# A change to a kernel

A Trainium2 kernel in Tile. Each change is traced through the code before it is run; then its result is given, and at the end why.

## The inputs

From the reference program:

~~~python
D_MODEL = 2048
BATCH = 1
SEQ = 256
DEPTH = 2
N_MIXERS = 2
N_GDN_LAYERS = (DEPTH + 1) // 2
N_DSA_LAYERS = DEPTH // 2
GDN_QK_HEADS = 16
GDN_V_HEADS = 32
GDN_DK = 128
GDN_DV = 128
GDN_CONV = 4
GDN_CHUNK = 64
GDN_QK_W = GDN_QK_HEADS * GDN_DK
GDN_V_W = GDN_V_HEADS * GDN_DV
GDN_IN_W = 2 * GDN_QK_W + 2 * GDN_V_W + 2 * GDN_V_HEADS
DSA_HEADS = 16
DSA_KV_HEADS = 4
DSA_GROUP = DSA_HEADS // DSA_KV_HEADS
DSA_DH = 128
IDX_HEADS = 16
IDX_DIM = 128
TOPK_MAX = 256
Q_BLOCK = 128
DSA_IN_W = DSA_HEADS * DSA_DH + 2 * DSA_KV_HEADS * DSA_DH + IDX_HEADS * IDX_DIM + IDX_DIM + IDX_HEADS
N_BUCKETS = 32
MAX_DISTANCE = 128
D_FF = 5120
FFN_CONV = 3
PLE_DIM = 256
DN_ALPHA = (2.0 * DEPTH) ** 0.25
DN_BETA = (8.0 * DEPTH) ** -0.25
LN_EPS = 1e-5
RMS_EPS = 1e-6
kernel_name = "hybrid_gdn_dsa_convglu_deepnorm"
~~~

The reference program's inputs, by name, type and shape:

~~~text
x: float32 [1, 256, 2048]
p: float32 [2, 1, 256, 256]
gdn_w_in: float32 [1, 2048, 12352]
gdn_conv_w: float32 [1, 4, 8192]
gdn_a_log: float32 [1, 32]
gdn_dt_bias: float32 [1, 32]
gdn_norm_g: float32 [1, 128]
gdn_w_o: float32 [1, 4096, 2048]
dsa_w_in: float32 [1, 2048, 5264]
dsa_kidx_ln_g: float32 [1, 128]
dsa_kidx_ln_b: float32 [1, 128]
dsa_w_o: float32 [1, 2048, 2048]
rel_bias: float32 [32, 16]
ln1_g: float32 [2, 2048]
ln1_b: float32 [2, 2048]
ffn_w_gate: float32 [2, 2048, 5120]
ffn_w_up: float32 [2, 2048, 5120]
ffn_conv_w: float32 [2, 3, 5120]
ffn_w_down: float32 [2, 5120, 2048]
ln2_g: float32 [2, 2048]
ln2_b: float32 [2, 2048]
ple_w_proj: float32 [2, 256, 2048]
ple_w_gate: float32 [2, 2048, 2048]
~~~

## The kernel

This version passes the check below. Parts that the changes do not touch are left out, as marked.

~~~python
import itertools
import math
from contextlib import ExitStack
import numpy as np
import concourse.bass as bass
from concourse import mybir
F32 = mybir.dt.float32
F32R = mybir.dt.float32r
I32 = mybir.dt.int32
AF = mybir.ActivationFunctionType
ALU = mybir.AluOpType
PSUM = bass.MemoryType.PSUM
DRAM = bass.MemoryType.DRAM
P = 128
S = 256
# ... lines 16 to 45 left out
    large = 16 + (np.log(f / np.float32(16)) / np.float32(math.log(8.0)) * np.float32(16)).astype(np.int32)
    b = np.where(d < 16, d, np.minimum(large, 31))
    return c, (np.arange(32)[:, None] == b[None, :]).astype(np.float32)
def bcast(ap, n, axis):
    dims = [list(x) for x in ap.ap]
    dims.insert(axis, [0, n])
    return bass.AP(tensor=ap.tensor, offset=ap.offset, ap=dims)
class Trunk:
    def __init__(self, nc, tc, ctx, t):
        self.low_last = False
        self.nc, self.tc, self.t = nc, tc, t
        pool = lambda **k: ctx.enter_context(tc.tile_pool(**k))
        self.const = pool(name="const", bufs=1)
        self.hl = pool(name="hl", bufs=3)
        self.xtp = pool(name="xtp", bufs=1)
# ... lines 61 to 67 stand in the diff
        cst = self.cst = self.cp.tile([P, C_CMIN - P], F32, tag="cst", name="cst")
        self.tri = cst[:, C_TRI - P:C_TRI - P + P]
        self.xinit = cst[:, C_XINIT - P:C_XINIT - P + 256]
        self.ones = cst[:, C_ONES - P:C_ONES - P + P]
        self.rep = cst[:, C_REP - P:C_REP - P + P]
# ... lines 73 to 86 stand in the diff
        if key in self.ready:
            return self.ready.pop(key)
        nc = self.nc
        shape = [P, nk, sum(n for _, n in cols)]
        raw = self.wp.tile(shape, F32, tag="raw", name="raw")
        o = 0
        for c0, n in cols:
            nc.sync.dma_start(out=raw[:, :, o:o + n],
                              in_=src[rows:rows + nk * P, c0:c0 + n].rearrange("(k p) n -> p k n", p=P))
            o += n
        hi, lo = own or (self.hl.tile(shape, F32R, tag=k, name=k) for k in ("hi", "lo"))
        with self.tc.high_priority(offset=W_AHEAD):
            act = nc.scalar.activation(hi, raw, AF.Copy)
            ins = nc.vector.tensor_tensor(lo, raw, hi.bitcast(F32), op=ALU.subtract)
        if self.first:
            for y, to in zip((act, ins), self.first):
                self.after(y, to)
            self.first = ()
        self.split_by = act, ins
        return hi, lo
    def early(self, *args, own=None):
        src, rows, nk, *cols = args
        self.ready[src.tensor.name, src.offset, rows, tuple(cols)] = self.weights(*args, own=own)
    def gemm_t_steps(self, src, c0, n, x, done, kt=KT):
        nc = self.nc
# ... lines 112 to 118 stand in the diff
                turns = ("lo", "hi") if k0 and self.low_last else ("hi", "lo")
                self.low_last = turns[1] == "lo"
                for part in turns:
                    stop = part == turns[1]
                    for k in range(nk):
                        last = stop and k0 + k == kt - 1
                        for (o, m), q in zip(nt, ps):
                            if part == "hi":
                                ins = nc.tensor.matmul(q[:m, :], hi[:, k, o:o + m],
                                                       x[:, k0 + k].rearrange("p a b -> p (a b)"),
                                                       start=k0 + k == 0, stop=last)
                            else:
                                ins = nc.tensor.matmul(q[:m, S:], lo[:, k, o:o + m], x[:, k0 + k, 0, :],
                                                       start=False, stop=last)
                        self.tail = self.recent = ins
                        if k == nk - 1 or (part == "hi" and k % 2):
                            next(self.inter, None)
                if k0 + nk < kt:
                    yield
            for (o, m), q in zip(nt, ps):
                done((c - c0 + o) // P, q[:m, :])
            yield
    def gemm_steps(self, src, c0, n, x, kt, done, also=(), end=1, held=None, pin=False):
# ... lines 142 to 148 stand in the diff
            last = group[-1] == starts[-1]
            parts = []
            for k0 in group:
                m = min(nk, kt - k0)
                hi, lo = self.weights(src, k0 * P, m, *cols)
                parts += [(k0 + k, hi[:, k, :], lo[:, k, :]) for k in range(m)]
            if last and held is not None:
                held()
            behind = self.last if last and (pin or held is not None) else None
            for halves in ((0,), (1,)) if last else (range(2),):
                for k, hi, lo in parts:
                    for a in halves:
                        xh, xl = (x(k)[:, j, a * P:(a + 1) * P] for j in range(2))
                        ins = nc.tensor.matmul(ps[a][:, :n], xh, hi, start=k == 0, stop=False)
                        if behind is not None:
                            self.after(ins, behind)
                        self.before = self.recent = nc.tensor.matmul(ps[a][:, :n], xl, hi, start=False, stop=False)
                    next(self.inter, None)
                for k, hi, lo in parts:
                    for a in halves:
                        self.last = self.recent = nc.tensor.matmul(ps[a][:, :n], x(k)[:, 0, a * P:(a + 1) * P], lo,
# ... lines 170 to 173 left out
            yield
    def parted(self, pool, name, n):
        a = self.big.tile([P, 32, 2, S], F32R, tag="big", name=name + "A")
        b = pool.tile([P, n - 32, 2, S], F32R, tag=name + "B", name=name + "B") if n > 32 else None
# ... lines 178 to 187 left out
    def fold(self, pool, out, ps):
        nc = self.nc
        m = ps.shape[0]
        t = pool.tile([P, S], F32, tag="fold", name="fold", bufs=2)
        nc.scalar.activation(t[:m], ps[:, S:], AF.Copy)
        nc.vector.tensor_tensor(out, ps[:, :S], t[:m], op=ALU.add)
    def split(self, hi, lo, src):
        return (self.nc.scalar.activation(hi, src, AF.Copy),
                self.nc.vector.tensor_tensor(lo, src, hi.bitcast(F32), op=ALU.subtract))
    def to_xT(self, xT, x, a, k0, to=None):
        ps = self.sp.tile([P, 4, P], F32, tag="sp", name="t_ps")
        for k in range(4):
            self.turned = self.nc.tensor.transpose(ps[:, k], x[:, k * P:(k + 1) * P], self.ident)
            if to is not None:
                self.after(self.turned, to)
        return self.split(xT[:, k0:k0 + 4, 0, a * P:(a + 1) * P], xT[:, k0:k0 + 4, 1, a * P:(a + 1) * P], ps)
    def rows(self, pool, src, n, tag, bufs=1, start=None):
        r = pool.tile([P, n], F32, tag=tag, name=tag, bufs=bufs)
        ins = self.nc.gpsimd.dma_start(out=r, in_=bass.AP(tensor=src.tensor, offset=src.offset, ap=[[0, P], [1, n]]))
        if start is not None:
            self.after(ins, start, sync=True)
        return r
    def residual(self, xb, ps, st):
        self.nc.vector.scalar_tensor_tensor(xb, xb, ALPHA, ps, op0=ALU.mult, op1=ALU.add)
# ... lines 212 to 218 left out
    def rsqrt(self, pool, z, n):
# ... lines 220 to 226 left out
        for _ in range(3):
# ... lines 228 to 231 left out
    def scale_of(self, pool, st, a):
# ... lines 233 to 241 left out
        for _ in range(3):
# ... lines 243 to 247 left out
    def layer_norm(self, pool, g, b, gb, copies):
        nc, x, xT = self.nc, self.x, self.xT
        (_, r0, nm0), (m1, r1, _) = self.scales
        with self.tc.high_priority():
            parts, lows, pieces = [], [], []
            for k0, n in ((0, 2), (2, 2), (4, 4), (8, 4), (12, 4)):
                x0 = x[:, 0, k0 * P:(k0 + n) * P]
                pieces.append(nc.scalar.activation(x0, x0, AF.Identity, scale=r0, bias=nm0))
            for k0 in range(0, KT, 2):
                n = 2 if k0 < 4 else 0 if k0 % 4 else 4
                if n:
                    x1 = x[:, 1, k0 * P:(k0 + n) * P]
                    ins = nc.vector.tensor_scalar(x1, x1, m1, r1, op0=ALU.subtract, op1=ALU.mult)
                    if k0 >= 4:
                        self.after(pieces[k0 // 4 + 1], parts[k0 // 4 - 1])
                        self.after(ins, lows[k0 // 4 - 1])
                ps = self.sp.tile([P, 2, S], F32, tag="bk" if k0 % 4 else "sp", name="n_ps")
                for k in range(2):
                    for a in range(2):
                        ins = nc.tensor.transpose(ps[:, k, a * P:(a + 1) * P],
                                                  x[:, a, (k0 + k) * P:(k0 + k + 1) * P], self.ident)
                        self.after(ins, self.last if k0 else self.before)
                xb = pool.tile([P, 2, S], F32, tag="xb", name="xb", bufs=2)
                for k in range(2):
                    gk, bk = gb[:, k0 + k:k0 + k + 1], gb[:, KT + k0 + k:KT + k0 + k + 1]
                    if k0 or not k:
                        ins = nc.scalar.activation(xb[:, k], ps[:, k], AF.Identity, scale=gk, bias=bk)
                        if k0 < 4 and not k:
                            self.after(copies[k0 // 2], ins)
                    else:
                        nc.vector.tensor_scalar(xb[:, k], ps[:, k], gk, bk, op0=ALU.mult, op1=ALU.add)
                parts.append(ins)
                for k in range(2) if not k0 else (slice(0, 2),):
                    hi, lo = (xT[:, k0:k0 + 2, j][:, k] for j in range(2))
                    nc.vector.tensor_copy(hi, xb[:, k])
                    low = nc.vector.tensor_tensor(lo, xb[:, k], hi.bitcast(F32), op=ALU.subtract)
                lows.append(low)
                if k0 == 2:
                    for y, to in zip(self.split_by, (ins, low)):
                        self.after(y, to)
        def affine(pool, nb, start, bufs=1):
# ... lines 289 to 296 left out
    def gdn_gates(self, pool, w, gk):
        nc, t = self.nc, self.t
        ab, dt, al, gr = w[:64, 0:S], w[:, 256:288], w[:, 288:320], w[:64, 320:448]
# ... lines 300 to 303 left out
        self.after(nc.scalar.activation(al, al, AF.Exp), self.halves[0])
        yield
        ps = self.sp.tile([P, 2, 64], F32, tag="sp", name="ab_ps")
# ... lines 307 to 312 left out
        nc.scalar.activation(e, e, AF.Exp, scale=-1.0)
# ... lines 314 to 325 left out
        nc.scalar.activation(self.beta, ps[:, :, 32:64], AF.Exp, scale=-1.0)
        nc.vector.tensor_scalar(self.beta, self.beta, 1.0, None, op0=ALU.add)
        nc.vector.reciprocal(self.beta, self.beta)
        self.gc = gk.tile([P, 2, 32], F32, tag="gc", name="gc")
        self.ngc = gk.tile([P, 2, 32], F32, tag="ngc", name="ngc")
        self.gout = gk.tile([P, 32], F32, tag="go", name="go")
        g64 = g.rearrange("p a h -> p (a h)")
        pc = self.sp.tile([P, 256], F32, tag="sp", name="gc_ps")
        nc.tensor.matmul(pc[:, 0:64], self.tri, g64, start=True, stop=True)
        nc.tensor.matmul(pc[:, 64:96], self.ones, g[:, 0], start=True, stop=True)
        nc.tensor.matmul(pc[:64, 128:256], g64, self.tri, start=True, stop=True)
        nc.vector.tensor_copy(self.gc.rearrange("p a h -> p (a h)"), pc[:, 0:64])
        nc.vector.tensor_scalar(self.ngc, self.gc, -1.0, None, op0=ALU.mult)
        nc.vector.tensor_tensor(self.gout, pc[:, 64:96], self.gc[:, 0], op=ALU.subtract)
        nc.vector.tensor_copy(gr, pc[:64, 128:256])
        self.grow = self.dr.tile([64, P], F32, tag="grow", name="grow", bufs=1)
        nc.gpsimd.dma_start(out=self.grow, in_=gr)
    def gdn(self, ahead):
        nc, tc, t = self.nc, self.tc, self.t
        oT = self.oT = self.big.tile([P, 32, 2, S], F32R, tag="big", name="oT")
# ... lines 346 to 352 stand in the diff
                k0 = 4 * nb
                if not nb:
                    src, shape = t["gdn_w_in"], [P, 4, 256]
                    raw = self.wp.tile(shape, F32, tag="raw", name="raw")
                    tiles = [self.hl.tile(shape, F32R, tag=k, name=k) for k in ("hi", "lo")]
                    self.ready[src.tensor.name, src.offset, 0, ((2048, 256),)] = tiles
                for k in (0, 2):
                    nc.sync.dma_start(out=xs[nb][:, k:k + 2], in_=t["x_t"][:, k0 + k:k0 + k + 2])
                    if not nb:
                        nc.sync.dma_start(out=raw[:, k:k + 2], in_=src[k * P:(k + 2) * P, 2048:2304].rearrange(
                            "(k p) n -> p k n", p=P))
                for k in (0, 2):
                    hi, lo = (self.xT[:, k0 + k:k0 + k + 2, j] for j in range(2))
                    self.halves = self.split(hi, lo, xs[nb][:, k:k + 2])
                    if not nb:
                        self.split(*(x[:, k:k + 2] for x in tiles), raw[:, k:k + 2])
                later = {0: [(w[:, 256 + 32 * i:288 + 32 * i], bass.AP(tensor=t[k].tensor, offset=t[k].offset,
                                                                       ap=[[0, P], [1, 32]]))
                             for i, k in enumerate(("gdn_dt_bias", "gdn_a_log"))],
# ... lines 372 to 374 left out
                for out, src in later:
                    self.after(nc.gpsimd.dma_start(out=out, in_=src), self.halves[0], sync=True)
# ... lines 377 to 379 left out
    def gdn_groups(self, pool, gk, cw, ng, oT, load, gates, ahead):
# ... lines 381 to 384 left out
        LB = pool.tile([P, 2, 6, P], F32, tag="LB", name="LB")
        nc.gpsimd.memset(LB, 0.0)
        pair = lambda c, b: (0, 3, 5)[c] + b - c - 1
        pads = [pool.tile([P, 3 + S], F32, tag=f"pd{i}", name=f"pd{i}") for i in range(2)]
        for pd in pads:
            nc.gpsimd.memset(pd[:, 0:3], 0.0)
        h4 = range(4)
        pause = lambda n: itertools.repeat(None, n)
        five = lambda ap: ap.rearrange("p (j r) t -> p j r t", r=2)
        def conv(n0, out):
            def done(n, ps):
                pd = pads[n % 2]
                self.fold(pool, pd[:, 3:], ps)
                ac = pool.tile([P, S], F32, tag="ac", name="ac", bufs=2)
                w = cw[:, :, n0 + n]
                nc.scalar.activation(ac, pd[:, 3:], AF.Identity, scale=w[:, 3:4])
                for k in (2, 1, 0):
                    nc.vector.scalar_tensor_tensor(ac, pd[:, k:k + S], w[:, k:k + 1], ac, op0=ALU.mult, op1=ALU.add)
                o = out(n)
                block = lambda a: ac[:, a * P:(a + 1) * P].rearrange("p (b i) -> p b i", b=4)
                for o, c in zip(o, (block(0), block(1))) if isinstance(o, list) else ((o, ac),):
# ... lines 406 to 454 stand in the diff
                def tile(n):
                    if not n:
                        s[x] = pool.tile([P, 2, S], F32, tag=x, name=x)
                    return s[x][:, n]
                return tile
            steps = (self.gemm_t_steps(w_in, 2048 + 256 * g, 256, self.xT, conv(16 + 2 * g, out("k"))),
                     self.gemm_t_steps(w_in, 256 * g, 256, self.xT, conv(2 * g, out("q"))))
            if not g:
                for nb in range(4):
                    load(nb)
                    if nb:
                        next(steps[1])
                    self.first = self.halves
                    next(steps[0])
                next(steps[1])
                next(gates)
            for i, x in enumerate(steps):
                for j, _ in enumerate(x):
# ... lines 473 to 475 left out
        def gram(k, y, pin=True):
            p1 = self.sp.tile([P, 2, S], F32, tag="sp", name="g1_ps")
            p2 = self.sp.tile([P, 2, P], F32, tag="sp", name="g2_ps")
            for j in range(2):
                for ins in (nc.tensor.matmul(p1[:, j], k[:, j, 0:P], y[:, j], start=True, stop=True),
                            nc.tensor.matmul(p2[:, j], k[:, j, P:S], y[:, j, P:S], start=True, stop=True)):
                    if pin:
                        self.behind(ins)
            return p1, p2
        def sums(s):
            g = s["g"]
            small = lambda tag, *shape: pool.tile([P, *shape], F32, tag=tag, name=tag, bufs=2)
            ss, ik = small("ss", 4), small("ik", 4)
            s["gram"] = gram(s["k"], s["k"], g > 0)
            for a, ps in enumerate(s["gram"]):
                for h in range(2):
                    d = pool.tile([P, P], F32, tag="sqs", name="dg")
                    nc.vector.scalar_tensor_tensor(d, ps[:, h, 0:P], 1.0, self.ident, op0=ALU.mult, op1=ALU.mult,
                                                   accum_out=ss[:, 2 * h + a:2 * h + a + 1])
            yield
            c, x8 = s["c"], s["x8"] = small("c", 2, 2, 2), small("x8", 2, 8)
            nc.vector.tensor_scalar(ss, ss, 4 * RMS_EPS, None, op0=ALU.add)
            rk = self.rsqrt(pool, ss, 4)
            nc.vector.tensor_tensor(ik, rk, rk, op=ALU.mult)
            jar = lambda ap: bcast(ap.rearrange("p (j a) -> p a j", a=2), 2, 3)
            beta = self.beta[:, :, 4 * g:4 * g + 4].rearrange("p a (j r) -> p a j r", r=2)
            nc.vector.tensor_tensor(c, beta, jar(ik), op=ALU.mult)
            flat = lambda ap: ap.rearrange("p a j r -> p (a j r)")
            nc.vector.tensor_scalar(x8[:, 1], flat(c), -1.0, None, op0=ALU.mult)
# ... lines 505 to 530 stand in the diff
            for h in range(2):
                for a in range(2):
                    self.behind(nc.tensor.matmul(pss[:, 2 * h + a:][:, 0:1], s["sq"][:, h, a * P:(a + 1) * P],
                                                 self.ones[:, 0:1], start=True, stop=True))
            ps8 = self.sp.tile([P, 16, 4], F32, tag="sp", name="s8_ps")
            self.behind(nc.tensor.matmul(ps8.rearrange("p e h -> p (e h)"), self.rep, s["xm"].rearrange("p b e -> p (b e)"),
                                         start=True, stop=True))
            xh = pool.tile([P, 16, 4], F32, tag="xm", name="xh")
            nc.vector.tensor_tensor(xh, ps8, bcast(self.blk, 16, 1), op=ALU.mult)
            s8 = s["s8"] = pool.tile([P, 4, 2, 2], F32, tag="s8", name="s8", bufs=2)
            nc.vector.tensor_reduce(s8.rearrange("p b q a -> p (b q a)"), xh, axis=mybir.AxisListType.X, op=ALU.add)
# ... lines 542 to 551 stand in the diff
            nc.vector.tensor_tensor(five(s["qo"]), bcast(p1[:, :, P:S], 2, 2), five(s["qo"]), op=ALU.mult)
            yield from pause(3)
            nc.vector.tensor_tensor(five(s["n21"]), bcast(rr, 2, 2), five(s["n21"]), op=ALU.mult)
        def substitute(s):
            ld = s["ld"]
            xi = pool.tile([P, 8, 32], F32, tag="xi", name="xi")
            tmp = pool.tile([P, 8, 32], F32, tag="xt", name="xt")
            nc.gpsimd.tensor_copy(xi, self.xinit.rearrange("p (c j) -> p c j", c=8))
            for i in range(31):
                w, m = 31 - i, i // 4 + 1
                nc.gpsimd.tensor_tensor(tmp[:, :m, :w], bcast(ld[:, i + 1:, i], m, 1),
                                        xi[:, :m, i:i + 1].to_broadcast([P, m, w]), op=ALU.mult)
                nc.gpsimd.tensor_tensor(xi[:, :m, i + 1:], xi[:, :m, i + 1:], tmp[:, :m, :w], op=ALU.subtract)
            tt = s["tt"] = self.dr.tile([8, 4, 8, 4, 32], F32, tag="tt", name="tt")
            for e in range(4):
                nc.gpsimd.dma_start(out=tt[:, :, :, e].rearrange("q b c j -> (q b) c j"), in_=xi[32 * e:32 * e + 32])
        def inverses(s):
            for h in h4:
                nc.gpsimd.dma_start(out=pm[32 * h:32 * h + 32, :, :, 32 * h:32 * h + 32].rearrange("p a b j -> p (a b) j"),
# ... lines 571 to 577 stand in the diff
            steps = self.gemm_t_steps(w_in, 4096 + 512 * g, 512, self.xT,
                                      conv(32 + 4 * g, lambda n: [x[:, :, n] for x in v]))
            if not g:
                next(steps)
                next(gates, None)
# ... lines 583 to 591 stand in the diff
            self.go_(steps)
            def turn(a):
                vs = pool.tile([P, 4, P], F32, tag="vs", name="vs")
                ps = self.sp.tile([P, 4, P], F32, tag="bk" if a else "sp", name="v_ps")
                for b in range(4):
                    self.behind(nc.tensor.transpose(ps[:, b], v[a][:, b].rearrange("p h i -> p (h i)"), self.ident))
                for b in range(4):
                    nc.scalar.activation(vs[:, b], ps[:, b], AF.Identity, scale=s["s8"][:, b, 0, a:a + 1])
                s["vs"] = vs
# ... lines 601 to 607 stand in the diff
            for j, _ in enumerate(self.gemm_steps(w_in, 8192 + 512 * s["g"], 512, lambda k: self.xT[:, k], KT, done)):
                if rest:
                    rest.pop(0)()
        def solve(s):
            u = s["u"] = pool.tile([P, 2, 4, P], F32, tag="u", name="u")
            bank = lambda name: self.sp.tile([P, P], F32, tag="bk", name=name)
            for a in range(2):
                if a:
                    ps = self.sp.tile([P, 4, 4, 32], F32, tag="bk", name="x_ps")
                    for h in h4:
                        self.behind(nc.tensor.matmul(ps[:, :, h], u[:, 0, h],
                                                     s["n21"][:, h].rearrange("p (b i) -> p b i", b=4),
                                                     start=True, stop=True))
                    with self.tc.high_priority():
                        nc.vector.scalar_tensor_tensor(s["v1"], ps, -2.0, s["v1"], op0=ALU.mult, op1=ALU.add)
                    yield from pause(2)
                    s["turn"](1)
                    yield from pause(2)
                y = pool.tile([P, 4, P], F32, tag="y", name="ys", bufs=2)
                for b in range(4):
                    r = s["vs"][:, b]
                    if b:
                        ps = bank("l_ps")
                        for c in range(b):
                            self.behind(nc.tensor.matmul(ps, LB[:, a, pair(c, b)], y[:, c], start=not c, stop=c == b - 1))
# ... lines 633 to 636 left out
                        yield from pause(2)
                    ps = bank("y_ps")
                    self.behind(nc.tensor.matmul(ps, pm[:, a, b], r, start=True, stop=True))
# ... lines 640 to 644 left out
                    yield from pause(2)
                yield
        def outputs(s):
            g, u = s["g"], s["u"]
            ss = pool.tile([P, 2, 2, 2], F32, tag="oss", name="oss", bufs=2)
            f = pool.tile([P, 2, 2, 2], F32, tag="of", name="of", bufs=2)
            parts = []
            for a in range(2):
                ps = self.sp.tile([P, 4, P], F32, tag="bk", name="o_ps")
                for h in h4:
                    if a:
                        self.behind(nc.tensor.matmul(ps[:, h], s["qo"][:, h], u[:, 0, h], start=True, stop=False))
                    self.behind(nc.tensor.matmul(ps[:, h], s["qd"][:, a, h], u[:, a, h], start=not a, stop=True))
# ... lines 658 to 663 left out
                yield from pause(2)
            fa = self.rsqrt(pool, f.rearrange("p a j r -> p (a j r)"), 8)
            def gate(a):
                ot = pool.tile([P, 4, P], F32, tag="y", name="ot", bufs=2)
                for h in h4:
                    ins = nc.vector.scalar_tensor_tensor(ot[:, h], parts[a][:, h], fa[:, 4 * a + h:4 * a + h + 1],
                                                         s["zs"][:, a, h * P:(h + 1) * P], op0=ALU.mult, op1=ALU.mult)
                def turn():
                    ps = self.sp.tile([P, 4, P], F32, tag="bk", name="ot_ps")
                    for h in h4:
                        t = self.behind(nc.tensor.transpose(ps[:, h], ot[:, h], self.ident))
                        if not h:
                            self.after(t, ins, sync=True)
                    hi = oT[:, 4 * g:4 * g + 4, 0, a * P:(a + 1) * P]
                    lo = oT[:, 4 * g:4 * g + 4, 1, a * P:(a + 1) * P]
                    nc.scalar.activation(hi, ps, AF.Identity, scale=ng)
                    nc.vector.scalar_tensor_tensor(lo, ps, ng, hi.bitcast(F32), op0=ALU.mult, op1=ALU.subtract)
                return turn
            rest.extend([gate(a) for a in range(2)])
        def finish(s, n):
            steps = [itertools.chain(pause(0 if s["g"] else 4), solve(s), outputs(s))]
            if n is not None:
                steps.append(itertools.chain(pause(8), mixes(n)))
            while steps:
# ... lines 688 to 694 stand in the diff
        rest, s = [], keys(0)
        for g in range(8):
            turn = values(s)
            if g < 7:
                if not g:
                    zgate(s, [])
                    self.inter = itertools.chain(pause(3), mixes(s))
                n = keys(g + 1)
                flush()
                inverses(s)
                rest[:0] = turn + [lambda: None]
                self.inter = front(n)
# ... lines 707 to 716 stand in the diff
            if g < 7:
                substitute(n)
                self.inter = finish(s, n)
                s = n
        self.inter = finish(s, None)
        ahead(4, ())
        flush()
        ahead(3, ())
        for turn in rest:
            turn()
    BLOCKS = ((0, 512), (512, 512), (1024, 512), (1536, 512))
    def project_steps(self, src, h, kt, i, **how):
        c, n = self.BLOCKS[i]
        def done(a, ps):
            self.residual(self.x[:, a, c:c + n], ps, self.st[:, a, i])
# ... lines 732 to 734 left out
    def project(self, pool, src, h, kt, g, b, cols, prepare, lead, side=1, begun=None):
        nc, blocks = self.nc, self.BLOCKS
        self.st = pool.tile([P, 2, len(blocks), 6], F32, tag="st", name="st")
# ... lines 738 to 742 left out
        fetch, fill = prepare()
        for i in range(side, len(blocks) - 1):
            self.go_(steps(i))
        fetch()
# ... lines 747 to 749 left out
        last = steps(len(blocks) - 1, end=2, held=held)
        for _ in range(kt // 2 - 2):
# ... lines 752 to 754 left out
        late = self.split_by
        with self.tc.high_priority():
            copies = fill()[-2:]
        self.split_by = late
        return self.layer_norm(pool, g, b, gb, copies)
    def ffn(self, i, affine):
        nc, tc, t = self.nc, self.tc, self.t
        with tc.tile_pool(name="hp", bufs=1) as hp, tc.tile_pool(name="fp", bufs=1) as pool:
# ... lines 763 to 766 left out
            pads = [pool.tile([P, 2 + S], F32, tag=f"fpd{i}", name=f"fpd{i}") for i in range(2)]
            for pd in pads:
                nc.gpsimd.memset(pd[:, 0:2], 0.0)
            def gate(n, ps):
                pd = pads[n % 2]
                self.fold(pool, pd[:, 2:], ps)
                ac = gates[n] = pool.tile([P, S], F32, tag="fac", name="fac", bufs=3)
                nc.scalar.activation(ac, pd[:, 2:], AF.Identity, scale=cw[:, 2, n:n + 1])
                for k in (1, 0):
                    nc.vector.scalar_tensor_tensor(ac, pd[:, k:k + S], cw[:, k, n:n + 1], ac,
                                                   op0=ALU.mult, op1=ALU.add)
                self.mark = nc.scalar.activation(ac, ac, AF.Silu)
            def up(n, ps):
                h = pool.tile([P, S], F32, tag="fh", name="fh", bufs=2)
# ... lines 781 to 800 left out
    def prepare(self, i, pool):
# ... lines 802 to 807 left out
        pT = pool.tile([P, 2, 2, S], F32R, tag="pT", name="pT")
        self.split(pT[:, :, 0], pT[:, :, 1], pt)
        left = [0, 1, 2, 3]
        def fetch():
            for j in range(2):
                own = [self.xT[:, k:k + 2].rearrange("p k a s -> p k (a s)") for k in (8 + 4 * j, 10 + 4 * j)]
                self.early(t["ple_w_proj"][i], 0, 2, (left[j] * 512, 512), own=own)
        def fill():
            ins = []
            for _ in range(2):
                nb = left.pop(0)
                self.gemm(t["ple_w_proj"][i], nb * 512, 512, lambda k: pT[:, k], 2, lambda a, ps: ins.append(
                    nc.scalar.activation(pw[:, a, nb * 512:(nb + 1) * 512], ps, AF.Copy)), pin=True)
            return ins
        self.fill = fetch, fill
        return self.fill
    def ple(self, i, affine, xT=None, out=None):
        nc, tc, t, x = self.nc, self.tc, self.t, self.x
        rest = []
        def turn():
            if rest:
                rest.pop(0)()
        with tc.tile_pool(name="pp", bufs=1) as pool:
# ... lines 831 to 846 left out
            for j in range(7):
                for a, g in enumerate(steps[:2]):
# ... lines 849 to 857 left out
            for i, g in enumerate(steps[2:]):
                for j, _ in enumerate(g):
                    if 0 < j < 7:
                        turn()
# ... lines 862 to 867 left out
        return turn
    def distances(self, pool):
# ... lines 870 to 874 left out
        yield
        ps = self.sp.tile([16, NR], F32, tag="sp", name="f_ps")
        nc.tensor.matmul(ps, rb, oh, start=True, stop=True)
        fs = pool.tile([16, NR], F32, tag="xb", name="fs", bufs=2)
        nc.vector.tensor_copy(fs, ps)
        fd = self.dr.tile([16, NR], F32, tag="fd", name="fd", bufs=1)
        nc.gpsimd.dma_start(out=fd, in_=fs)
        R = 16 * NR
        fx = self.fx = self.dr.tile([P, R + 1], F32, tag="fx", name="fx", bufs=1)
        for o in range(0, R, R // 8):
            yield
            ins = nc.gpsimd.dma_start(out=fx[:, o:o + R // 8], in_=bass.AP(tensor=fd.tensor, offset=fd.offset + o,
                                                                           ap=[[0, P], [1, R // 8]]))
            self.after(ins, self.mark, sync=True)
    def dsa(self, pool, xT, oT, rest):
        nc, tc, t = self.nc, self.tc, self.t
        w_in = t["dsa_w_in"]
        span = (P, S)
# ... lines 893 to 896 left out
        kiT = pool.tile([P, S], F32, tag="kiT", name="kiT")
# ... lines 898 to 903 left out
        def keys():
# ... lines 905 to 912 left out
            for a in range(2):
                y = ki[:, a, :P]
                nc.vector.scalar_tensor_tensor(y, y, mv[:, a, 0:1], g, op0=ALU.subtract, op1=ALU.mult)
                nc.vector.scalar_tensor_tensor(y, y, r[:, a:a + 1], b, op0=ALU.mult, op1=ALU.add)
            nc.vector.tensor_scalar(wi, ki[:, :, P:], 1.0 / (4.0 * math.sqrt(128.0)), None, op0=ALU.mult)
        def turn():
# ... lines 919 to 924 left out
        def spaced(steps):
            for j, _ in enumerate(steps):
# ... lines 927 to 933 left out
        def index(h, ps):
            qi = pool.tile([P, S], F32, tag="qi", name="qi", bufs=2)
# ... lines 936 to 940 left out
        def score(h, qi):
            p2 = self.sp.tile([P, 3 * P], F32, tag="sp", name="sc_ps")
            parts = (p2[:, 0:P], p2[:, P:])
            for a in range(2):
                self.after(nc.tensor.matmul(parts[a], qi[:, a * P:(a + 1) * P], kiT[:, :span[a]],
                                            start=True, stop=True), self.tail)
            rl = pool.tile([P, 3 * P], F32, tag="rl", name="rl", bufs=2)
            self.mark = nc.scalar.activation(rl, p2, AF.Relu)
            for a, r in enumerate((rl[:, 0:P], rl[:, P:])):
# ... lines 950 to 956 left out
        for _ in range(2):
# ... lines 958 to 961 left out
        bias = [pool.tile([P, 16, span[a]], F32, tag=f"bias{a}", name=f"bias{a}") for a in range(2)]
        def scores(n, ps):
            index(n + 2, ps)
            if n < 8:
                a, h = n // 4, n % 4 * 4
                ins = nc.gpsimd.dma_start(out=bias[a][:, h:h + 4],
                                          in_=bass.AP(tensor=fx.tensor, offset=fx.offset + 255 - P * a + NR * h,
                                                      ap=[[R, P], [NR, 4], [1, span[a]]]))
                self.after(ins, self.mark, sync=True)
# ... lines 971 to 973 left out
        for _ in range(6):
            next(rows)
        turn()
# ... lines 977 to 981 left out
        for a in range(2):
# ... lines 983 to 991 left out
            for h in range(16):
                nc.gpsimd.tensor_tensor(bias[a][:, h], bias[a][:, h], sc[a], op=ALU.add)
        kT = pool.tile([P, 4, S], F32, tag="kT", name="kT")
        self.gemm_t(w_in, 2048, 512, xT, lambda n, ps: self.fold(pool, kT[:, n], ps))
        def attend(h, ps):
            j = h // 4
            q = pool.tile([P, S], F32, tag="qq", name="qq", bufs=2)
# ... lines 999 to 1005 left out
            for a in range(2):
                nc.vector.scalar_tensor_tensor(pr[:, sl[a]], lg[:, sl[a]], 128.0 ** -0.5, bias[a][:, h],
                                               op0=ALU.mult, op1=ALU.add)
                nc.vector.tensor_reduce(sm[:, a:a + 1], pr[:, sl[a]], axis=mybir.AxisListType.X, op=ALU.max, negate=True)
                nc.scalar.activation(pr[:, sl[a]], pr[:, sl[a]], AF.Exp, bias=sm[:, a:a + 1], accum_out=sm[:, 2 + a:3 + a])
# ... lines 1011 to 1014 left out
            def turn():
                tp = self.sp.tile([P, 3, P], F32, tag="bk", name="tp_ps")
                for m in range(3):
                    self.after(nc.tensor.transpose(tp[:, m], pr[:, m * P:(m + 1) * P], self.ident), self.tail)
                nc.scalar.activation(pT, tp, AF.Copy)
            def mix():
                po = self.sp.tile([P, S], F32, tag="bk", name="po_ps")
                vs = [v[:, a, j * P:(j + 1) * P] for a in range(2)]
                self.after(nc.tensor.matmul(po[:, 0:P], vs[0], pT[:, 0], start=True, stop=True), self.tail)
# ... lines 1024 to 1026 left out
            due.append([2, turn])
# ... lines 1028 to 1031 left out
    def run(self, out):
# ... lines 1033 to 1049 left out
        big = self.big.tile([P, 32, 2, S], F32R, tag="big", name="xT2")
# ... lines 1051 to 1067 left out
def kernel(**inputs):
    import concourse.bacc as bacc
    import concourse.tile as tile
    from concourse.bass_utils import run_bass_kernel_spmd
# ... lines 1072 to 1077 left out
    host["x_t"] = np.ascontiguousarray(host["x"].reshape(S, KT, P).transpose(2, 1, 0))
    host["conv_t"] = np.ascontiguousarray(host["gdn_conv_w"].reshape(4, 64, P).transpose(2, 0, 1))
    host["fconv_t"] = np.ascontiguousarray(host.pop("ffn_conv_w").reshape(2, 3, D_FF // P, P).transpose(0, 3, 1, 2))
    host["p_t"] = np.ascontiguousarray(host.pop("p").reshape(2, S, 2, P).transpose(0, 3, 2, 1))
    for n in ("ln1", "ln2"):
        host[f"{n}_t"] = np.ascontiguousarray(
            np.stack([host[f"{n}_{k}"].reshape(2, KT, P) for k in "gb"], 1).transpose(0, 3, 1, 2).reshape(2, P, 2 * KT))
# ... lines 1085 to 1089 left out
    out = nc.dram_tensor("out_0", (1, S, D), F32, kind="ExternalOutput").ap()
# ... lines 1091 to 1094 left out
~~~

## The check

Each version is built for the chip and then run in the instruction-level simulator with its race detector on. The run must end, and the outputs must be finite and agree with the reference within bounds. A version can fail by a data race, a semaphore race, a deadlock, NaN or inf, wrong values, a read of memory that it has not written, or a refusal by the build. The simulator fills memory that was never written with NaN and refuses most reads of bytes that still belong to an earlier tile. Tile gives a tile its slot at its first write; tiles of one tag take their slots in the order in which the code first writes them, while other ready work may be reordered; a deadlock over slots is found when the kernel is built.

## Change 1, to the kernel above

~~~diff
--- before.py
+++ after.py
@@ -61,7 +61,7 @@
         self.big = pool(name="big", bufs=1)
         self.cp = pool(name="cp", bufs=1, side="right")
         self.wp = pool(name="wp", bufs=4, side="right")
-        self.mm = pool(name="mm", bufs=4, space=PSUM)
+        self.mm = pool(name="mm", bufs=2, space=PSUM)
         self.sp = pool(name="sp", bufs=2, space=PSUM)
         self.dr = pool(name="dr", bufs=2, space=DRAM)
         self.ident = self.const.tile([P, P], F32, tag="ident", name="ident")
@@ -73,14 +73,17 @@
         self.blk = cst[:, C_BLK - P:C_BLK - P + 4]
         self.qmin = cst[:, C_QMIN - P:C_QMIN - P + P]
         self.xT = self.xtp.tile([P, KT, 2, S], F32R, tag="xT", name="xT")
-        self.loose = False
+        self.turn = 0
         self.first, self.ready, self.inter = (), {}, iter(())
     def after(self, ins, to, sync=False):
         kind = mybir.DependencyClass.Sync if sync else mybir.DependencyClass.NoSync
         self.tc.add_manual_dep(ins.ins, to.ins.name, mybir.DependencyInfo(kind, mybir.DependencyReason.DATA),
                                reason="order")
+    def banks(self, n):
+        self.turn = 1 - self.turn
+        return [self.mm.tile([P, 512], F32, tag=f"mm{self.turn}", name="mm_ps") for _ in range(n)]
     def behind(self, ins):
-        self.after(ins, self.tail if self.loose else self.recent)
+        self.after(ins, self.recent)
         return ins
     def weights(self, src, rows, nk, *cols, own=None):
         key = (src.tensor.name, src.offset, rows, cols)
@@ -112,7 +115,7 @@
         for c in range(c0, c0 + n, 256):
             w = min(256, c0 + n - c)
             nt = [(o, min(P, w - o)) for o in range(0, w, P)]
-            ps = [self.mm.tile([P, 512], F32, tag="mm", name="mm_ps") for _ in nt]
+            ps = self.banks(len(nt))
             nk = 1024 // w
             for k0 in range(0, kt, nk):
                 hi, lo = self.weights(src, k0 * P, nk, (c, w))
@@ -142,7 +145,7 @@
         nc = self.nc
         cols = ((c0, n), *also)
         n = sum(m for _, m in cols)
-        ps = [self.mm.tile([P, 512], F32, tag="mm", name="b_ps") for _ in range(2)]
+        ps = self.banks(2)
         nk = min(1 << (1024 // n).bit_length() - 1, kt)
         starts = list(range(0, kt, nk))
         for group in [[k0] for k0 in starts[:-end]] + [starts[-end:]]:
@@ -346,7 +349,7 @@
         with tc.tile_pool(name="gk", bufs=1) as gk, tc.tile_pool(name="gw", bufs=1) as pool:
             cw = gk.tile([P, 4, 64], F32, tag="cw", name="cw")
             ng = gk.tile([P, 1], F32, tag="ng", name="ng")
-            xs = [pool.tile([P, 4, S], F32, tag=k, name="x_in", bufs=2 if k == "qd" else 1)
+            xs = [pool.tile([P, 4, S], F32, tag=k, name="x_in", bufs=1 if k == "u" else 2)
                   for k in ("qd", "qd", "zs", "u")]
             w = pool.tile([P, 1024], F32, tag="L", name="gates")
             def load(nb):
@@ -406,49 +409,56 @@
                     nc.scalar.activation(o, c, AF.Tanh, scale=0.5)
                     nc.vector.scalar_tensor_tensor(o, o, 1.0, c, op0=ALU.add, op1=ALU.mult)
             return done
+        def late(s, ins):
+            return self.behind(ins) if s["g"] else ins
+        def fetch(s):
+            dm = s["qd"] = pool.tile([P, 2, 4, P], F32, tag="qd", name="qd", bufs=2)
+            late(s, nc.sync.dma_start(out=dm, in_=bass.AP(tensor=self.grow.tensor, offset=self.grow.offset + 4 * s["g"] * P,
+                                                            ap=[[0, P], [32 * P, 2], [1, 4 * P]])))
+            yield from pause(4)
         def decays(s):
-            g = s["g"]
-            dm = s["qd"] = pool.tile([P, 2, 4, P], F32, tag="qd", name="qd", bufs=2)
-            nc.sync.dma_start(out=dm, in_=bass.AP(tensor=self.grow.tensor, offset=self.grow.offset + 4 * g * P,
-                                                    ap=[[0, P], [32 * P, 2], [1, 4 * P]]))
-            yield from pause(4)
+            g, dm = s["g"], s["qd"]
             L = s["L"] = pool.tile([P, 4, 2, P], F32, tag="L", name="L")
             for a in range(2):
                 for h in h4:
-                    ins = nc.scalar.activation(L[:, h, a], dm[:, a, h], AF.Relu,
-                                               bias=self.ngc[:, a, 4 * g + h:4 * g + h + 1])
-                    if g:
-                        self.behind(ins)
+                    late(s, nc.scalar.activation(L[:, h, a], dm[:, a, h], AF.Relu,
+                                                 bias=self.ngc[:, a, 4 * g + h:4 * g + h + 1]))
                 nc.scalar.activation(L[:, :, a], L[:, :, a], AF.Exp, scale=-1.0)
                 yield
         def causal(s):
             g, dm = s["g"], s["qd"]
             do = s["qo"] = pool.tile([P, 4, P], F32, tag="qo", name="qo", bufs=2)
             for h in h4:
-                nc.scalar.activation(do[:, h], dm[:, 1, h], AF.Exp, bias=self.gout[:, 4 * g + h:4 * g + h + 1])
+                late(s, nc.scalar.activation(do[:, h], dm[:, 1, h], AF.Exp, bias=self.gout[:, 4 * g + h:4 * g + h + 1]))
             yield
             n21 = s["n21"] = pool.tile([P, 4, P], F32, tag="n21", name="n21", bufs=2)
             nc.vector.tensor_tensor(five(n21), bcast(s["gram"][0][:, :, P:S], 2, 2), five(do), op=ALU.mult)
             for a in range(2):
                 for h in h4:
                     gc = self.gc[:, a, 4 * g + h:4 * g + h + 1]
-                    nc.vector.scalar_tensor_tensor(dm[:, a, h], dm[:, a, h], gc, self.qmin, op0=ALU.subtract, op1=ALU.min)
+                    late(s, nc.vector.scalar_tensor_tensor(dm[:, a, h], dm[:, a, h], gc, self.qmin,
+                                                           op0=ALU.subtract, op1=ALU.min))
                 nc.scalar.activation(dm[:, a], dm[:, a], AF.Exp)
                 yield
-            yield
-            gt = s["gt"] = pool.tile([P, 2, 4, P], F32, tag="gt", name="gt")
+            gt = s["gt"] = pool.tile([P, 2, 4, P], F32, tag="ld" if g else "L", name="gt")
             for a, ps in enumerate(s["gram"]):
                 nc.vector.tensor_tensor(five(gt[:, a]), bcast(ps[:, :, 0:P], 2, 2), five(dm[:, a]), op=ALU.mult)
             yield
-            lo = s["lo"] = self.dr.tile([32, 2, 4, 6, 32], F32, tag="lb", name="lo")
-            for c in range(3):
-                nc.sync.dma_start(out=lo.rearrange("k a h n j -> k (a h) (n j)")[:, :, 32 * pair(c, c + 1):][:, :, :96 - 32 * c],
-                                  in_=gt[32 * c:32 * c + 32, :, :, 32 * c + 32:].rearrange("k a h i -> k (a h) i"))
             sq = s["sq"] = pool.tile([P, 2, S], F32, tag="y0", name="sq")
             nc.scalar.activation(sq, s["q"], AF.Square)
             xm = s["xm"] = pool.tile([P, 4, 16], F32, tag="xm", name="xm")
             nc.vector.tensor_tensor(xm, bcast(s["x8"].rearrange("p q e -> p (q e)"), 4, 1), bcast(self.blk, 16, 2),
                                     op=ALU.mult)
+            yield from pause(2)
+            lo = s["lo"] = self.dr.tile([32, 2, 4, 6, 32], F32, tag="lb", name="lo")
+            for c in range(3):
+                late(s, nc.sync.dma_start(
+                    out=lo.rearrange("k a h n j -> k (a h) (n j)")[:, :, 32 * pair(c, c + 1):][:, :, :96 - 32 * c],
+                    in_=gt[32 * c:32 * c + 32, :, :, 32 * c + 32:].rearrange("k a h i -> k (a h) i")))
+                yield
+            if g:
+                yield
+                pieces(s)
         def keys(g, rest=()):
             s = {"g": g}
             def out(x):
@@ -505,26 +515,28 @@
             sv = x8[:, 0].rearrange("p (a j r) -> p a j r", a=2, j=2)
             nc.vector.tensor_tensor(sv, beta, jar(rk), op=ALU.mult)
             nc.vector.tensor_scalar(x8[:, 0], x8[:, 0], 0.5, None, op0=ALU.mult)
+            yield
             rd = s["rd"] = self.dr.tile([2, P], F32, tag="rd", name="rd")
-            nc.sync.dma_start(out=rd.rearrange("j p -> p j"), in_=rk.rearrange("p (j a) -> p a j", a=2)[:, 1])
-            yield
+            late(s, nc.sync.dma_start(out=rd.rearrange("j p -> p j"), in_=rk.rearrange("p (j a) -> p a j", a=2)[:, 1]))
         def blocks(s):
             g, c, L = (s[x] for x in ("g", "c", "L"))
-            p1, p2 = s["gram"]
-            for a, ps in enumerate((p1, p2)):
+            for a, ps in enumerate(s["gram"]):
                 for h in h4:
                     nc.vector.scalar_tensor_tensor(L[:, h, a], ps[:, h // 2, 0:P], c[:, a, h // 2, h % 2:h % 2 + 1],
                                                    L[:, h, a], op0=ALU.mult, op1=ALU.mult)
                 yield
-            lt = self.dr.tile([8, 4, 32, 32], F32, tag="lt", name="lt")
+            yield
+            lt = s["lt"] = self.dr.tile([8, 4, 32, 32], F32, tag="lt", name="lt")
             for b in range(4):
-                nc.sync.dma_start(out=lt[:, b].rearrange("q i j -> i q j"),
-                                    in_=L[32 * b:32 * b + 32, :, :, 32 * b:32 * b + 32].rearrange("p h a j -> p (h a) j"))
+                late(s, nc.sync.dma_start(
+                    out=lt[:, b].rearrange("q i j -> i q j"),
+                    in_=L[32 * b:32 * b + 32, :, :, 32 * b:32 * b + 32].rearrange("p h a j -> p (h a) j")))
+            yield
+        def pieces(s):
             ld = s["ld"] = pool.tile([P, 32, 32], F32, tag="ld", name="ld")
             for e in h4:
-                nc.sync.dma_start(out=ld[32 * e:32 * e + 32], in_=bass.AP(tensor=lt.tensor, offset=lt.offset,
-                                                                          ap=[[1024, 32], [1, 1024]]))
-            yield
+                late(s, nc.sync.dma_start(out=ld[32 * e:32 * e + 32], in_=bass.AP(
+                    tensor=s["lt"].tensor, offset=s["lt"].offset, ap=[[1024, 32], [1, 1024]])))
         def mixes(s):
             q, k, dm = (s[x] for x in ("q", "k", "qd"))
             pss = self.sp.tile([P, 4], F32, tag="sp", name="ss_ps")
@@ -542,10 +554,11 @@
             wq = s["wq"] = pool.tile([P, 2, 2], F32, tag="wq", name="wq", bufs=2)
             nc.vector.tensor_scalar(wq.rearrange("p h a -> p (h a)"), pss, 4 * RMS_EPS, RMS_EPS * 128.0,
                                     op0=ALU.add, op1=ALU.mult)
+            yield from pause(3)
             rr = pool.tile([P, 2, P], F32, tag="y0", name="rr")
-            nc.sync.dma_start(out=rr, in_=bass.AP(tensor=s["rd"].tensor, offset=s["rd"].offset,
-                                                  ap=[[0, P], [P, 2], [1, P]]))
-            yield from pause(4)
+            self.behind(nc.sync.dma_start(out=rr, in_=bass.AP(tensor=s["rd"].tensor, offset=s["rd"].offset,
+                                                              ap=[[0, P], [P, 2], [1, P]])))
+            yield from pause(2)
             p1, p2 = gram(k, q)
             for a, ps in enumerate((p1, p2)):
                 nc.vector.tensor_tensor(five(dm[:, a]), bcast(ps[:, :, 0:P], 2, 2), five(dm[:, a]), op=ALU.mult)
@@ -571,7 +584,8 @@
                                     in_=s["tt"][2 * h:2 * h + 2].rearrange("a b c e j -> (c e) (a b) j"))
             for h in h4:
                 for a in range(2):
-                    nc.sync.dma_start(out=LB[32 * h:32 * h + 32, a, :, 32 * h:32 * h + 32], in_=s["lo"][:, a, h])
+                    self.behind(nc.sync.dma_start(out=LB[32 * h:32 * h + 32, a, :, 32 * h:32 * h + 32],
+                                                  in_=s["lo"][:, a, h]))
         def values(s):
             g = s["g"]
             v = [pool.tile([P, 4, 4, 32], F32, tag=f"v{a}", name="v", bufs=1 + a) for a in range(2)]
@@ -583,9 +597,10 @@
                 next(steps)
                 next(steps)
                 with self.tc.high_priority():
-                    for x in (decays, sums, blocks):
+                    for x in (fetch, decays, sums, blocks):
                         for _ in x(s):
                             pass
+                    pieces(s)
                 for _ in causal(s):
                     pass
                 substitute(s)
@@ -601,7 +616,7 @@
             s["v1"], s["turn"] = v[1], turn
             return [lambda: turn(0)]
         def zgate(s, rest):
-            zs = s["zs"] = pool.tile([P, 2, 512], F32, tag="zs", name="zs")
+            zs = s["zs"] = pool.tile([P, 2, 512], F32, tag="zs", name="zs", bufs=2)
             def done(a, ps):
                 nc.scalar.activation(zs[:, a], ps, AF.Tanh, scale=0.5)
                 nc.vector.scalar_tensor_tensor(zs[:, a], zs[:, a], 1.0, ps, op0=ALU.add, op1=ALU.mult)
@@ -688,7 +703,7 @@
                 yield
                 steps = [x for x in steps if next(x, steps) is not steps]
         def front(s):
-            return itertools.chain(decays(s), sums(s), blocks(s), causal(s))
+            return itertools.chain(fetch(s), decays(s), sums(s), blocks(s), causal(s))
         def flush():
             for _ in self.inter:
                 pass
@@ -707,10 +722,8 @@
                 zgate(n, rest)
                 flush()
             else:
-                self.loose = True
                 ahead(3, ())
                 flush()
-                self.loose = False
                 rest.extend(turn)
                 ahead(3, rest)
                 inverses(s)
~~~

### Trace

1. The hunks, in order.
 - `self.mm` goes from `bufs=4` to `bufs=2`. `self.loose` goes and `self.turn = 0` comes. `banks(n)` takes tiles under tags `mm0`/`mm1`. `behind` always uses `self.recent`.
 - Both gemm generators call `self.banks`.
 - `xs` now declares tag `zs` with 2 buffers.
 - `decays` is split into `fetch` and `decays`. `late` adds an order edge for g > 0. `gt` moves to tag `ld` (g > 0) or `L` (g = 0). The `lo` DMAs move after `sq` and `xm`. `pieces` is called at the end of `causal` for g > 0.
 - In `sums`, the `rd` DMA moves past a yield. `blocks` loses the `ld` load, which becomes `pieces`.
 - `mixes` has new pauses and its `rr` DMA gets an edge. The LB DMAs in `inverses` get edges.
 - `values(0)` runs `fetch, decays, sums, blocks`, then `pieces`. `zs` gets `bufs=2`. `front` includes `fetch`. The last group loses the `loose` lines.

2. PSUM space. `mm` now has two tags of 2 buffers, each tile [128, 512] fp32, one 2 KiB bank: 4 banks. `sp` has tags `sp` and `bk` with 2 each: 4 banks. The sum is 8, exactly what the Trainium skill's PSUM page gives per partition. A third tag in `mm` would overflow, but both printed allocations are converted. No printed line uses `mm` otherwise.

3. SBUF space. `gt` was [P,2,4,P] fp32, 1024 words or 4 KiB, under its own tag. That tag disappears. `zs` is [P,2,512], also 4 KiB, and gains one slot. The net change in the `gw` pool is zero. Tags `L` and `ld` hold [P,4,2,P], [P,1024] and [P,32,32], all 1024 words, so the new `gt` enlarges neither.
 - Buffer counts per tag: `qd` is 2 in `xs` and in `fetch`. `zs` is 2 in `xs` and in `zgate`. `u` is 1 in `xs` and by pool default in `solve`. They agree.

4. Can alternating mm tags block? `keys(0)`: nb = 0 runs `next(steps[0])`, turn 1, two `mm1` tiles. nb = 1 runs `next(steps[1])`, turn 0, two `mm0` tiles. With w = 256, nk = 4 and KT = 16, each generator has four slabs. `steps[0]` ends its slabs at nb = 3, and `steps[1]` at the following `next`. Neither asks for a third pair before its own are drained by `done`.
 - Middle group: `keys(g+1)` consumes k and then q in sequence, `values` takes two pairs in sequence, and `zgate` takes one. Each earlier pair has its `done` emitted before a later request for the same tag.
 - Danger arises only if one generator stays open while two other `banks` calls occur. The second would return to the tag held open, whereas the old single tag had two free slots.

5. Places with open generators. In the last group, `values(7)` finishes through `go_`, then `ahead` advances its projection. Between the `ahead` calls stand `flush`, `inverses` and `self.inter = finish(s, None)`, none of which uses the `mm` pool. So no mm pair is requested there in printed lines.
 - `ple` interleaves `steps[:2]`, started one after the other: one takes each tag. `steps[2:]` run in sequence.
 - `project` opens `last` and later calls `fill`, which makes two gemms, the second on the tag of `last`. `fill` uses `pin=True`, which places its matmuls after `self.last`, and sits after the loop over `last`. Lines 752 to 754, which would exhaust it, are left out.
 - The lines between `rows` advances in `dsa`, and those handling `begun`, are left out too. This stays a residual risk, not a finding.

6. Is `gt` in tag `L` safe for g = 0? `values(0)` exhausts `decays`, `sums` and `blocks`. `blocks` last reads L with `in_=L[32 * b:32 * b + 32, ...]`, four DMAs. Then `pieces`, then `causal` writes `gt`. Those DMAs do not read `gt`, and no later line names `s["L"]`. The slot is released after the DMAs, with tracked dependencies. The next user, L of group 1, comes after the `lo` DMAs of group 0 in the code.

7. Is `gt` in tag `ld` safe for g > 0? Sequence for n = 1: ld(0) is written by `pieces(0)` and read by 31 GpSimd trips in `substitute(0)`, emitted inside `values(0)`. `front(1)` then writes gt(1) in that slot, and three `lo` DMAs read it. `pieces(1)` writes ld(1), and `substitute(1)` reads it after `flush`.
 - Does anything needed to free ld(0) come behind gt(1)? `substitute(0)` needs `self.xinit` and ld(0) only, both earlier. The order ld, gt, ld holds for n = 4 and n = 7 as well. There is no slot cycle.

8. Who writes what `pieces` reads? `s["lt"]` is now stored in `blocks`, and its four DMAs cover b = 0..3, [8, 32, 32] each, all 4 × 8 × 1024 elements. `pieces` reads 32 × 1024 = 32768 elements per e, the whole tile. The read is a DMA behind DMAs on the same engine. The Trainium skill's DMA page says a shared queue does not order them and a completion wait is required. Tile derives that wait from the tracked DRAM tile, through the AP built on `s["lt"].tensor`. The `rd` to `rr` and `grow` to `dm` paths have the same tracked form.

9. The moved `rd` DMA reads `rk` one yield later. Could another `rsqrt` overwrite it? Between them `zgate` may pop `rest`. Those entries are `turn(0)`, an empty lambda and the gate turns, none of which calls `rsqrt`. The next call is in `outputs`, after this front is flushed. For group 0 nothing intervenes.

10. Shared `y0` and `xm`. `sq` is read by the four `pss` matmuls before `rr` is first written, even with `pause(3)` inserted. `mixes` is flushed before the next `causal` writes `sq`. `xm` moved relative to `lo`, and its reader is still in `mixes`. The gram tiles of n are last read by `gt`, before any new `sp` tile of the next phase is required.

11. `zs` with 2 slots: zs(0) and zs(1) are both live after group 0. outputs(0) runs during `keys(2)` and reads zs(0) inside `gate`. zs(2) is written afterwards, in iteration 1. For n = 7, zs(5) has been consumed by outputs(5). The extra slot fits exactly.
 - qd: fetch(g+1) needs the slot of g−1, whose last reader is outputs(g−1), already flushed.

12. The added edges. `late` and `behind` name an earlier gemm matmul, so every edge points backwards in the code and no cycle arises from them alone. They are NoSync. Would one of them replace a real dependency on the same pair? `recent` is always a weight matmul, reading xT or oT and weights. The DMAs touch grow, dm, rk, rd, L, lt, ld, gt, lo, LB and rr, none of which such a matmul reads or writes. `self.recent` exists at first use, since `keys(0)` and `values(0)` ran gemms.
 - Without `loose`, the matmuls of finish(6) follow `self.recent` inside `ahead`. `ahead(3, ())` consumes early slabs of oT, written by groups whose turns are already emitted. Nothing in finish(6) is required by those matmuls.

13. Legality: the moved instructions keep their engines and operand memories. `late` returns the instruction, and `behind` also accepts DMAs and activations. Values do not change: `gt`, `lo` and `ld` hold the same data as before.

14. Weighing. No printed line yields a certain fault. The riskiest new access is `gt` in tag `ld`, closed by `substitute(0)` standing before `front(1)` and `pieces` after the `lo` DMAs. The remaining hazard is a slot deadlock at build, if an omitted section of `dsa` or `project` keeps one mm pair open across two other `banks` calls. The forecast is a pass.

Verdict before the run: it passes the check (chance of passing: 71 in 100).

### Result

The version passed the check. It also gave the right result on a Trainium2 chip.

## Why change 1 passed

A near version deadlocked:

~~~text
DeadlockException: Deadlock detected!
Tile zs_1254 (needed by I-1504, InstActivation from kernel.py::620) is waiting for a slot of tag 'zs' (without tag= or offset=, a tile's tag is its name) of pool 'gw' (bufs=1); all of that tag's slots are held by zs_844.
Tile mm_ps_1738 (needed by I-1746, InstMatmult from kernel.py::130) is waiting for a slot of tag 'mm1' of pool 'mm' (bufs=2); all of that tag's slots are held by mm_ps_1255, mm_ps_1256.
Tile hi_1845 (needed by I-1847, InstActivation from kernel.py::102) is waiting for a slot of tag 'hi' (without tag= or offset=, a tile's tag is its name) of pool 'hl' (bufs=3); all of that tag's slots are held by hi_1742, hi_1782, hi_1817.
[cut]
~~~

From that version to this one (the hunks that bear on the fault; 7 others are left out):

~~~diff
--- before.py
+++ after.py
@@ -350,5 +350,5 @@
             cw = gk.tile([P, 4, 64], F32, tag="cw", name="cw")
             ng = gk.tile([P, 1], F32, tag="ng", name="ng")
-            xs = [pool.tile([P, 4, S], F32, tag=k, name="x_in", bufs=2 if k == "qd" else 1)
+            xs = [pool.tile([P, 4, S], F32, tag=k, name="x_in", bufs=1 if k == "u" else 2)
                   for k in ("qd", "qd", "zs", "u")]
             w = pool.tile([P, 1024], F32, tag="L", name="gates")
@@ -616,5 +617,5 @@
             return [lambda: turn(0)]
         def zgate(s, rest):
-            zs = s["zs"] = pool.tile([P, 2, 512], F32, tag="zs", name="zs")
+            zs = s["zs"] = pool.tile([P, 2, 512], F32, tag="zs", name="zs", bufs=2)
             def done(a, ps):
                 nc.scalar.activation(zs[:, a], ps, AF.Tanh, scale=0.5)
~~~

`zs(1)` is written before `zs(0)` has been read. In iteration 0, `zgate(n, rest)` runs before `self.inter = finish(s, n)`, and only that `finish` leads to `outputs`, whose gates read `s["zs"]`. With one slot, the evacuation of `zgate`'s pair stalls and its two banks stay held. The line that prevents this is `tag="zs", name="zs", bufs=2`, with the matching count in `xs`.

The near run shows it. `zs_1254` waits for `zs_844`, and `mm_ps_1738` waits for `mm1`, held by `mm_ps_1255` and `mm_ps_1256`, numbered just after `zs_1254` and so likely its pair. The solve and output matmuls are pinned `behind` a gemm matmul that is likely queued behind that bank wait, so the gates never free `zs_844`. All `hi` slots then fill.

Before the change, `zs` also had one slot, but one `mm` tag had 4 buffers: two held, two left for later gemms. Alternating tags remove that escape. The deciding rule is that Tile releases a tile's slot only after every access to that tile; the message itself shows only which tiles hold the slots. The space is paid for by dropping the 4 KiB `gt` tag. The chip result is reported as right; the near version gave no program.

The trace in hindsight. Step 11 decided it: both `zs` live after group 0, and two slots fit, though it did not link them to the banks. Step 4 is false: "Danger arises only if one generator stays open while two other `banks` calls occur". In the near version `zgate`'s generator was likely exhausted, yet its pair stayed held because `done` waited for a `zs` slot. That `done` is emitted earlier does not show that it can run. Step 5 rested on left-out lines of `project` and `dsa`. The result settles that doubt for the build: no open pair there deadlocks.

To carry over. When a shared PSUM tag is split into alternating tags, check for each pair not only that its evacuation is emitted first but that the evacuation's destination has a free slot without needing work pinned behind later gemms.
